# A change to a kernel

A Trainium2 kernel in raw Bass. Each change is traced through the code before it is run; then its result is given, and at the end why.

## The inputs

From the reference program:

~~~python
D_MODEL = 1024
BATCH = 1
SEQ = 256
DEPTH = 2
N_A_LAYERS = (DEPTH + 1) // 2
N_B_LAYERS = DEPTH // 2
DIFF_HEAD_DIM = 64
DIFF_V_DIM = 2 * DIFF_HEAD_DIM
DIFF_HEADS = D_MODEL // DIFF_V_DIM
MOBA_HEAD_DIM = 64
MOBA_HEADS = D_MODEL // MOBA_HEAD_DIM
MOBA_BLOCK = 256
MOBA_TOPK = 3
D_FF = 4 * D_MODEL
REL_BUCKETS = 32
REL_MAX_DIST = 128
REL_HEADS = 2 * DIFF_HEADS
Q_BLOCK = 128
DEEPNORM_ALPHA = (2 * DEPTH) ** 0.25
DEEPNORM_BETA = (8 * DEPTH) ** -0.25
LN_EPS = 1e-5
DEPTH_2 = 1
EPS = 1e-6
NEG_INF = -1e30
FORCE_SCORE = 1e9
ROPE_THETA = 500000.0
A_HEADS = 8
A_KV_HEADS = 2
A_HEAD_DIM = 64
A_ROPE_DIM = A_HEAD_DIM // 4
CMP_LEN = 32
CMP_STRIDE = 16
CMP_HIDDEN = 256
SLC_LEN = 64
SLC_TOPK = 16
WINDOW = 512
A_WIDTH = A_HEADS * A_HEAD_DIM
A_KV_WIDTH = A_KV_HEADS * A_HEAD_DIM
B_HEADS = 8
Q_LORA = 256
KV_LORA = 128
B_NOPE = 64
B_ROPE = 32
B_V = 64
B_QK = B_NOPE + B_ROPE
B_WIDTH = B_HEADS * B_V
MIX_WIDTH = A_WIDTH + B_WIDTH
IN_WIDTH = sum(IN_SIZES)
P_HEADS = 8
def setup_inputs(seed=0):
    out = dict(first_inputs(seed))
    for name, value in second_inputs(seed + 1).items():
        if name != "x":
            out[name + "_2"] = value
    return out
def setup_inputs(seed=0):
    import zlib
    import numpy as np
    out = dict(_drawn_inputs(seed))
    spreads = {}
    factors = {'lam_a': 8.0,
     'subln_a': 8.0,
     'norm1_gain_2': 3.508,
     'nsa_q_gain_2': 8.0,
     'nsa_kc_gain_2': 8.0,
     'nsa_ks_gain_2': 8.0,
     'nsa_kw_gain_2': 8.0,
     'mla_q_lora_gain_2': 8.0,
     'mla_kv_lora_gain_2': 6.851,
     'mla_q_gain_2': 8.0,
     'mla_k_gain_2': 8.0,
     'out_gain_a_2': 5.706,
     'out_gain_b_2': 5.029,
     'norm2_gain_2': 8.0,
     'peer_w_q_2': 5.319,
     'peer_sub_keys_2': 5.234,
     'peer_u_2': 5.833,
     'peer_v_2': 5.228}
    for name, (base, spread) in spreads.items():
        noise = np.random.default_rng([zlib.crc32(name.encode()), seed]).standard_normal(out[name].shape)
        drawn = base * np.exp(spread * noise) if base else spread * noise
        out[name] = __import__('jax').numpy.asarray(drawn.astype(out[name].dtype))
    for name, factor in factors.items():
        out[name] = (out[name] * factor).astype(out[name].dtype)
    return out
~~~

## The kernel

This version passes the check below. Parts that the changes do not touch are left out, as marked.

~~~python
from contextlib import ExitStack, contextmanager
import math
import numpy as np
import concourse.bass as bass
from concourse import mybir
F32 = mybir.dt.float32
F32R = mybir.dt.float32r
U32 = mybir.dt.uint32
I32 = mybir.dt.int32
ALU = mybir.AluOpType
ACT = mybir.ActivationFunctionType
X = mybir.AxisListType.X
P = 128
D = 1024
S = 256
NT = S // P
NB = D // P
HALF = 512
HEADS = 16
HD = 64
# ... lines 21 to 65 left out
    count = np.broadcast_to(np.arange(TOPK), (P, TOPK))
    return np.concatenate([np.eye(P), causal, cmp_mask.reshape(P, -1), row_seen, count],
                          axis=1).astype(np.float32)
CO_ID, CO_CAUSAL, CO_CMP, CO_SEEN, CO_COUNT, CO_END = np.cumsum(
# ... lines 70 to 77 left out
    def take(self, name, n=1):
        self.skip(name, n)
        return self.seen[name] if self.trip is None else self.trip * self.per[name] + self.seen[name]
    @contextmanager
    def loop(self, trips, **per):
        before = dict(self.seen)
# ... lines 84 to 97 left out
def build(nc, T, out):
    with ExitStack() as ctx:
        sems = {}
        def sem(name):
            if name not in sems:
                sems[name] = ctx.enter_context(nc.semaphore(name))
            return sems[name]
        def sb(name, shape, dt=F32):
            return ctx.enter_context(nc.sbuf_tensor(name, shape, dt))
        const = sb("const", [P, CO_END])
        ident = const[:, CO_ID:CO_CAUSAL]
# ... lines 109 to 113 left out
        nat = sb("nat", [P, NT, D])
        with ExitStack() as over:
            def split(name, shape, dt=F32R):
                return over.enter_context(nc.sbuf_tensor(name, shape, dt))
            w_split = [[split("w0_high", [P, 2048]), split("w0_low", [P, 2048])]]
            act_low = split("act_low", [P, 2, HALF])
            act_sq = split("act_sq", [P, 2, HALF], F32)
            split("pad_to_sco_end", [P, 7280 - 6144], F32)
            w_split.append([split("w1_high", [P, 2048]), split("w1_low", [P, 2048])])
            hT_low = split("hT_low", [P, NB, S])
            hT_high = split("hT_high", [P, NB, S])
            act_high = split("act_high", [P, 2, HALF])
        with ExitStack() as over:
            hT_low_qkv = split("hT_low_qkv", [P, NB, S])
# ... lines 128 to 133 stand in the diff
            uv_mk = split("uv_mk", [P, 2, 2048], F32)
            split("pad_to_relu", [P, 16496 - 13424], F32)
            uv_gain = split("uv_gain", [P, 2, 2048], F32)
        with ExitStack() as over:
            split("pad_to_arena", [P, 30088], F32)
            split_u = split("split_u", [P, 8192])
            split_v = split("split_v", [P, 8192])
        proj = sb("proj", [P, NT, C_END])
        prob = sb("prob", [P, 2, 2, 384])
# ... lines 143 to 239 left out
        pairs = flat_sco[:, 1024:1280]
# ... lines 241 to 254 left out
        ps = [ctx.enter_context(nc.psum_tensor(f"ps{i}", [P, HALF], F32)) for i in range(8)]
# ... lines 256 to 266 left out
        def _(sp):
# ... lines 268 to 270 left out
            def chunk(dst, *srcs, landed=None):
                slot = turn[0] % 4
                turn[0] += 1
                load(ring, slot, f"ring{slot}", dst, *srcs, landed=landed and f"{landed}{slot}_landed")
            def load(where, slot, name, dst, *srcs, landed=None):
                if used.get(name):
                    sp.wait_ge(sem(name + "_used"), count.take(name + "_used"))
                used[name] = True
                for n, src in enumerate(srcs):
                    sp.dma_start(dst(where[:, slot, :], n), src).then_inc(sem(landed or name + "_landed"), 16)
# ... lines 281 to 300 left out
            def mlp_chunks(layer):
                up, down = T["w_up"][layer], T["w_down"][layer]
# ... lines 303 to 332 left out
            for j in range(8):
# ... lines 334 to 338 left out
                slot = turn[0] % 4
# ... lines 340 to 352 left out
            for j, name in enumerate(("flow_landed", "x_landed", "const_landed", "raw1_landed")):
                slot = turn[0] % 4
# ... lines 355 to 368 left out
        def _(pe):
            count = Count(pe)
            turn = [0]
            def landed(name):
                pe.wait_ge(sem(name + "_landed"), count.take(name + "_landed", 16))
            def slot_of_turn():
                slot = turn[0] % 4
# ... lines 376 to 381 stand in the diff
                        pe.wait_ge(sem(ready), count.take(ready))
                    for c in range(NB):
                        last = pe.transpose(ps[4 + c // 2][:, (c % 2) * S + t * P:(c % 2) * S + t * P + P],
                                            src[:, t, c * P:(c + 1) * P], ident)
                        if t == NT - 1 and c % 2:
                            last.then_inc(sem("turned_s" if split else "turned_v" if c < 4 else "turned_a"), 1)
# ... lines 388 to 390 left out
            def project(b, part, reverse=False):
                pe.wait_ge(sem(f"qk_split{part}"), count.take(f"qk_split{part}"))
                if part == 1:
                    pe.sem_inc(sem(f"qk{b}_used"), 1)
                for c in range(NB):
                    turned = [x[:, c, :] for x in (hT_high, hT_low_qkv)]
                    if reverse:
                        turned = [tokens_reversed(x) for x in turned]
                    last = product(ps[4 + part][:, 0:S], [x[:, c * P:(c + 1) * P] for x in qk_split[part]],
                                   turned, start=(c == 0), stop=(c == NB - 1))
                last.then_inc(sem("proj_ready"), 1)
            def values():
                for c in range(NB):
                    if c % 2 == 0:
                        pe.wait_ge(sem("hT_split"), count.take("hT_split"))
                    pe.wait_ge(sem(f"w{c % 2}_split"), count.take(f"w{c % 2}_split"))
                    if c % 2:
                        pe.sem_inc(sem(f"ring{c // 2}_used"), 1)
# ... lines 409 to 414 left out
                    if c < NB - 4:
                        last.then_inc(sem(f"w{c % 2}_used"), 1)
# ... lines 417 to 424 left out
            def turn_tile(src, t):
                pe.wait_ge(sem("h_ready"), count.take("h_ready"))
                for c in range(NB):
                    last = pe.transpose(ps[4 + 2 * t + c // 4][:, (c % 4) * P:(c % 4 + 1) * P], src[:, t, c * P:(c + 1) * P],
                                        ident)
                    if c % 4 == 3:
                        last.then_inc(sem("turned_s"), 1)
            def values_by_tile():
                turn_tile(h, 0)
                pe.wait_ge(sem("hT_split"), count.take("hT_split"))
                for c in range(4):
                    pe.wait_ge(sem(f"w{c % 2}_split"), count.take(f"w{c % 2}_split"))
                    if c % 2:
                        pe.sem_inc(sem(f"ring{c // 2}_used"), 1)
# ... lines 439 to 442 left out
                pe.wait_ge(sem("hT_split"), count.take("hT_split", 2))
                for c in range(4):
                    for k in (2, 3):
                        last = value_product(1, c, k)
                    if c:
                        last.then_inc(sem(("", "qk0_used", "w0_used", "w1_used")[c]), 1)
                pe.wait_ge(sem("hT_split"), count.take("hT_split"))
                for c in range(4, NB):
                    pe.wait_ge(sem(f"w{c % 2}_split"), count.take(f"w{c % 2}_split"))
                    if c % 2:
                        pe.sem_inc(sem(f"ring{c // 2}_used"), 1)
# ... lines 454 to 466 left out
            def turn_probs(b):
                for m in range(2):
                    pe.wait_ge(sem("probs_ready"), count.take("probs_ready", 2))
                    for k in range(3):
                        last = pe.transpose(ps[2 + m][:, k * P:(k + 1) * P], prob[:, b, m, k * P:(k + 1) * P], ident)
# ... lines 472 to 481 left out
                last.then_inc(sem("weighed"), 1)
            def attend_block(f, b, dv, more=True):
                pe.wait_ge(sem("qkT_ready"), count.take("qkT_ready", 2))
# ... lines 485 to 490 stand in the diff
                weigh(b, lambda m, t: val[:, t, bass.ds(f * P + (m * 64 if dv == 64 else 0), dv)], dv)
            def attention_layer(dv, first=False):
                if first:
# ... lines 494 to 496 left out
                project(0, 0, reverse=True)
# ... lines 498 to 500 left out
                with count.loop(3, qk_split0=2, qk_split1=2, qkT_ready=4, probs_ready=8, probT_v=2, probT_a=2) as i:
                    for b in range(2):
                        attend_block(i * 2 + b, b, dv)
# ... lines 504 to 510 stand in the diff
                pe.matmul(dst, a[0], b[0], start=start, stop=False, skip_group_check=True)
# ... lines 512 to 520 stand in the diff
                        c = 2 * j + cc
                        if n < 2 and j == 3:
                            take_half(j % 2, n, slot)
# ... lines 524 to 531 stand in the diff
                        last.then_inc(sem(f"w{j % 2}_used"), 1)
                pe.wait_ge(sem("acc_ready"), count.take("acc_ready", 4))
                pe.sem_inc(sem("w1_used"), 1)
            def up(b, first=False, pair=1):
                for fb in range(2):
                    for c in range(NB):
                        if first and fb == 0 and c % 2 == 0:
                            pe.wait_ge(sem("hT_split"), count.take("hT_split"))
                        if fb == 0 and c % 4 == 0:
                            take_half(pair, c // 4, 2 * b)
                        at = c * 256 + fb * P
                        last = product(ps[4 + b][:, fb * S:(fb + 1) * S], [x[:, at:at + P] for x in w_split[pair]],
                                       [x[:, c, :] for x in (hT_high, hT_low)], start=(c == 0), stop=(c == NB - 1))
                last.then_inc(sem("up_ready"), 1)
            def down_product(b, fb, k, first=False, final=False):
                at = fb * S + (k // 2) * P
                cut = slice((k % 2) * HALF, (k % 2 + 1) * HALF)
                w = (final_high[fb], final_low[fb]) if final else [x[:, fb * D:fb * D + D] for x in w_split[0]]
                last = product(ps[k][:, :], [x[:, b, at:at + P] for x in (act_high, act_low)], [x[:, cut] for x in w],
                               start=(first and fb == 0), stop=(final and fb == 1))
# ... lines 552 to 554 left out
            def down(b, first=False):
# ... lines 556 to 560 left out
                last.then_inc(sem("w0_used"), 1)
            def last_downs():
                pe.wait_ge(sem("act_ready"), count.take("act_ready"))
                for fb in range(2):
                    take_half(0, fb, 1)
# ... lines 566 to 569 left out
                for fb in range(2):
                    take_half(1, fb, 3)
# ... lines 572 to 577 left out
                last.then_inc(sem("w0_used"), 1)
                for k in (2, 3):
                    for fb in range(2):
                        down_product(1, fb, k, final=True)
                pe.wait_ge(sem("acc_ready"), count.take("acc_ready", 4))
# ... lines 583 to 589 stand in the diff
                down(1)
                up(1)
                with count.loop((N_CHUNK - 4) // 2, w0_split=4, w1_split=4, act_ready=2):
                    down(0)
                    up(0)
                    down(1)
                    up(1)
# ... lines 597 to 605 left out
            def key_scores(j):
                pe.wait_ge(sem("pq_ready"), count.take("pq_ready", 4))
                pe.sem_inc(sem(f"ring{PEER_SLOT}_used"), 1)
# ... lines 609 to 668 left out
            def turn_out(n, bank):
                half, t = divmod(n, NT)
                pe.wait_ge(sem("nat_ready"), count.take("nat_ready"))
# ... lines 672 to 674 left out
                last.then_inc(sem("turned_s"), 1)
            def out_product(k, c):
                t = k // 2
                cut = slice((k % 2) * HALF, (k % 2 + 1) * HALF)
# ... lines 679 to 686 left out
            def out_and_first_choice():
                pe.wait_ge(sem("hT_split"), count.take("hT_split"))
                pe.wait_ge(sem("w0_split"), count.take("w0_split", 4))
# ... lines 690 to 695 left out
                pe.wait_ge(sem("hT_split"), count.take("hT_split", 2))
                pe.wait_ge(sem("w0_split"), count.take("w0_split", 2))
# ... lines 698 to 720 left out
                pe.wait_ge(sem("hT_split"), count.take("hT_split"))
# ... lines 722 to 729 left out
            def peer():
# ... lines 731 to 733 left out
                pe.sem_inc(sem(f"ring{PEER_SLOT}_used"), 1)
# ... lines 735 to 756 left out
            def hybrid_attention():
# ... lines 758 to 765 left out
                def take_in(c, half):
                    name = w_in_names[c]
                    pe.wait_ge(sem(name + "_split"), count.take(name + "_split"))
                    if half:
                        pe.sem_inc(sem(f"ring{c % 4}_used"), 1)
                turn_tile(h, 0)
                pe.wait_ge(sem("hT_split"), count.take("hT_split"))
# ... lines 773 to 779 left out
                pe.wait_ge(sem("hT_split"), count.take("hT_split", 3))
                for c in range(NB):
# ... lines 782 to 785 left out
                    if c < 5:
                        last.then_inc(sem(w_in_names[c] + "_used"), 1)
                pe.wait_ge(sem("a_side_done"), count.take("a_side_done", 4))
                pe.sem_inc(sem("w1_used"), 1)
# ... lines 790 to 833 left out
                for slot in slots:
                    pe.sem_inc(sem(f"ring{slot}_used"), 1)
                turn[0] += 2
                pe.wait_ge(sem("hidden_ready"), count.take("hidden_ready"))
                pe.transpose(ps[4][:, P:2 * P], hidden_rows, ident).then_inc(sem("hidden_done"), 1)
# ... lines 839 to 845 left out
                pe.wait_ge(sem("nat_ready"), count.take("nat_ready"))
# ... lines 847 to 857 left out
                pe.transpose(ps[5][:, P:P + 30], kc_twice, ident[0:30, 0:30]).then_inc(sem("kc_turned"), 1)
# ... lines 859 to 902 left out
            pe.wait_ge(sem("bias_in_landed"), count.take("bias_in_landed", 32))
            pe.wait_ge(sem("relb_set"), count.take("relb_set"))
            pe.matmul(ps[0][0:HEADS, 0:384], relb_sb, bucket_sb, start=True, stop=True).then_inc(sem("bias_rows_ready"), 1)
            pe.wait_ge(sem("const_landed"), count.take("const_landed", 16))
# ... lines 907 to 918 stand in the diff
            hybrid_attention()
            out_and_first_choice()
            peer()
        @block.scalar
        def _(sc):
# ... lines 924 to 928 left out
                        .then_inc(sem("hT_a"), 1)
            def take_tile(t):
                for c in range(2, 4):
                    sc.wait_ge(sem("turned_a"), count.take("turned_a"))
# ... lines 933 to 952 stand in the diff
            def take_tile_high(t):
                for n in range(2):
                    sc.wait_ge(sem("turned_s"), count.take("turned_s"))
                    sc.activation(hT_high[:, 4 * n:4 * n + 4, t * P:(t + 1) * P],
                                  ps[4 + 2 * t + n][:, :].rearrange("p (c s) -> p c s", c=4), ACT.Copy)\
                        .then_inc(sem("hT_high"), 1)
            def v_high(layer, c, free=None):
                if c % 2 == 0:
                    sc.wait_ge(sem(f"raw{c // 2}_landed"), count.take(f"raw{c // 2}_landed", 16))
                if free:
                    sc.wait_ge(sem(free), count.take(free))
                sc.activation(v_parts[layer][c][0], ring[:, c // 2, (c % 2) * D:(c % 2 + 1) * D], ACT.Copy)\
                    .then_inc(sem("w_high"), 1)
            def qk_high(b, part):
                if part == 0:
                    sc.wait_ge(sem(f"qk{b}_landed"), count.take(f"qk{b}_landed", 16))
                sc.activation(qk_split[part][0][:, :], qkring[:, b, part * D:(part + 1) * D], ACT.Copy)\
                    .then_inc(sem("w_high"), 1)
# ... lines 971 to 995 left out
            def exps(b):
                for m in range(2):
                    for t, (a, z) in enumerate(((0, P), (P, 384))):
                        sc.wait_ge(sem("sco_ready"), count.take("sco_ready"))
                        sc.activation(prob[:, b, m, a:z], sco[:, b, m, a:z], ACT.Exp, bias=peak[:, b, m, t:t + 1],
                                      scale=-1.0, accum_out=total[:, b, m, t:t + 1]).then_inc(sem("probs_ready"), 1)
            def take_probT():
                sc.wait_ge(sem("probT_a_turned"), count.take("probT_a_turned"))
                sc.activation(probT[:, 1, :], ps[3][:, 0:384], ACT.Copy).then_inc(sem("probT_a"), 1)
            def take_projection(b, part):
                sc.wait_ge(sem("proj_ready"), count.take("proj_ready"))
                sc.activation(qkT[:, b, part, :], ps[4 + part][:, 0:S], ACT.Copy,
                              scale=-(HD ** -0.5) if part == 0 else 1.0).then_inc(sem("qkT_ready"), 1)
            def attend_block(b, more=True, split=True):
                exps(b)
                if more:
                    take_projection(1 - b, 0)
                if split:
                    qk_high(b, 0)
                take_probT()
                if more:
                    take_projection(1 - b, 1)
                if split:
                    qk_high(b, 1)
            def attention_layer(first=False):
# ... lines 1021 to 1032 left out
                else:
# ... lines 1034 to 1036 left out
                    v_high(1, 3, "w1_used")
# ... lines 1038 to 1040 left out
                    v_high(1, 6, "w1_used")
                    v_high(1, 7, "w0_used")
# ... lines 1043 to 1048 left out
                take_projection(0, 0)
                qk_high(1, 0)
                take_projection(0, 1)
                qk_high(1, 1)
# ... lines 1053 to 1071 stand in the diff
                split_high(2, 1, "w1_used")
                def step(b, more=True, first=False):
                    if first:
                        split_high(2 * b + 1, 0, "up_ready")
                    elif more:
                        split_high(2 - 2 * b, 1, "up_ready")
# ... lines 1078 to 1083 left out
                    if more and not first:
                        split_high(2 * b + 1, 0, "w0_used")
                step(0, first=True)
                with count.loop(N_CHUNK // 2 - 1, up_ready=2, relu_ready=2, w0_used=2, raw0_landed=16, raw1_landed=16,
# ... lines 1088 to 1104 left out
            def turned_high(n, bank):
                half, t = divmod(n, NT)
                sc.wait_ge(sem("turned_s"), count.take("turned_s"))
                sc.activation(hT_high[:, 4 * half:4 * half + 4, t * P:(t + 1) * P],
                              ps[bank][:, :].rearrange("p (c s) -> p c s", c=4), ACT.Copy).then_inc(sem("hT_high"), 1)
# ... lines 1110 to 1114 left out
            def out_and_first_choice():
# ... lines 1116 to 1126 left out
                for n, bank in enumerate((4, 5, 0, 1)):
                    at = slice(2 * P + n * HALF, min(2 * P + (n + 1) * HALF, 2048))
                    sc.wait_ge(sem("keys_turned"), count.take("keys_turned"))
                    sc.activation(keysT[:, at], ps[bank][:, 0:at.stop - at.start], ACT.Copy).then_inc(sem("keysT_ready"), 1)
# ... lines 1131 to 1181 left out
            def hybrid_attention():
# ... lines 1183 to 1246 left out
                def take_low_rank(n, bank):
                    sc.wait_ge(sem("m_turned_a"), count.take("m_turned_a"))
                    sc.activation((mqT, mkT)[n % 2][:, 2 * (n // 2):2 * (n // 2) + 2, :],
                                  ps[bank][0:QK, :].rearrange("p (h s) -> p h s", h=2), ACT.Copy).then_inc(sem("mT_a"), 1)
# ... lines 1251 to 1268 left out
            def in_high(c, free=None):
                sc.wait_ge(sem(f"raw{c % 4}_landed"), count.take(f"raw{c % 4}_landed", 16))
                if free:
                    sc.wait_ge(sem(free), count.take(free))
                for a, z in ((0, D), (D, C_END)):
                    sc.activation(w_in_pairs[w_in_place[c]][0][:, a:z], ring[:, c % 4, a:z], ACT.Copy, scale=gain1_turned[:, c:c + 1])\
                        .then_inc(sem("w_high"), 1)
# ... lines 1276 to 1294 left out
        def _(po):
# ... lines 1296 to 1309 left out
            def power(dst, src, ready, done):
                po.wait_ge(sem(ready), count.take(ready))
# ... lines 1312 to 1339 left out
            for dst, src in loads:
                po.dma_start(dst, src, allow_slow_non_contiguous=True).then_inc(sem("small_landed"), 16)
# ... lines 1342 to 1344 left out
            for dst, src in ((wide_gain[:, 1, 0:HALF], "out_gain_a_2"),
                             (wide_gain[:, 1, HALF:D], "out_gain_b_2"), (wide_gain[:, 2, :], "norm2_gain_2")):
                po.dma_start(dst, to_partitions(T[src][0])).then_inc(sem("gains_landed"), 16)
# ... lines 1348 to 1375 left out
            def rope(x):
# ... lines 1377 to 1386 left out
                po.sem_inc(sem("mqk_ready"), 1)
# ... lines 1388 to 1391 left out
            def split_out(j, slot, landed, between=lambda cc: None):
                po.wait_ge(sem(landed), count.take(landed, 16))
                for cc in range(2):
                    po.tensor_copy(w_out_high[j][cc], ring[:, slot, cc * D:(cc + 1) * D]).then_inc(sem("rope_step"), 1)
# ... lines 1396 to 1399 left out
                    po.sem_inc(sem("w0_split"), 1)
# ... lines 1401 to 1416 left out
            po.sem_inc(sem("ring2_used"), 1)
# ... lines 1418 to 1423 left out
            def alone():
                po.sem_inc(sem("gathers_due"), 1)
            def gather(t, k):
                po.indirect_dma_start(slots[k], None, T["peer_uv"],
                                      bass.IndirectOffsetOnAxis(ap=expert[:, 16 * t + k:16 * t + k + 1], axis=0))\
                    .then_inc(sem(f"uv{k}_landed"), 16)
# ... lines 1430 to 1464 left out
        def _(ve):
# ... lines 1466 to 1472 left out
                    ve.tensor_copy(hT[:, 2 * c:2 * c + 2, :], ps[4 + c][:, :].rearrange("p (c s) -> p c s", c=2))\
                        .then_inc(sem("hT_v"), 1)
            def take_rows(t, bank):
                ve.wait_ge(sem("turned_v"), count.take("turned_v"))
# ... lines 1477 to 1487 stand in the diff
                    else:
                        src = src.rearrange("p (c s) -> p c s", c=2)
                    ve.tensor_tensor(dst, src, high, ALU.subtract).then_inc(sem("hT_split"), 1)
            def split_low(slot, pair, width=2048):
                for half in range(2):
                    ve.wait_ge(sem("w_high"), count.take("w_high"))
# ... lines 1494 to 1500 stand in the diff
                    part = slice(4 * n, 4 * n + 4)
                    ve.tensor_tensor(low[:, part, t * P:(t + 1) * P], ps[4 + 2 * t + n][:, :].rearrange("p (c s) -> p c s", c=4),
                                     hT_high[:, part, t * P:(t + 1) * P].bitcast(F32), ALU.subtract).then_inc(sem("hT_split"), 1)
            def v_low(layer, c):
                ve.wait_ge(sem("w_high"), count.take("w_high"))
                high, low = v_parts[layer][c]
                ve.tensor_tensor(low, ring[:, c // 2, (c % 2) * D:(c % 2 + 1) * D], high.bitcast(F32), ALU.subtract)\
                    .then_inc(sem(f"w{c % 2}_split"), 1)
            def qk_low(b, part):
                ve.wait_ge(sem("w_high"), count.take("w_high"))
# ... lines 1511 to 1525 left out
            def take_probT(b):
                ve.wait_ge(sem("probT_v_turned"), count.take("probT_v_turned"))
                ve.tensor_copy(probT[:, 0, :], ps[2][:, 0:384]).then_inc(sem("probT_v"), 1)
# ... lines 1529 to 1562 left out
            def attend_block(f, b, finish, first=False, split=True):
                add_rel_bias(b, f)
                if first:
                    take_probT(b)
                else:
                    finish(f - 1, 1 - b, lambda: take_probT(b))
                if split:
                    qk_low(b, 0)
                    qk_low(b, 1)
            def attention_layer(finish):
# ... lines 1573 to 1580 left out
                else:
                    v_low(1, 1)
                    layer_norm_by_tile(1, meanwhile=[lambda: take_tile_low(0, hT_low_qkv), lambda: v_low(1, 2)])
                    v_low(1, 3)
                    take_tile_low(1, hT_low_qkv)
# ... lines 1586 to 1592 left out
                count.skip("acc_ready", 2)
                qk_low(1, 0)
                qk_low(1, 1)
                if finish is differential:
# ... lines 1597 to 1602 stand in the diff
                    ve.wait_ge(sem("acc_ready"), count.take("acc_ready"))
                    part = h[:, t, k * HALF:(k + 1) * HALF]
                    then(ve.tensor_tensor(part, part, ps[2 * t + k][:, :], ALU.add))
                    ve.sem_inc(sem("h_ready"), 1)
                ve.sem_inc(sem("norm_due"), 1)
# ... lines 1608 to 1612 left out
            def mean(t):
# ... lines 1614 to 1616 left out
                ve.sem_inc(sem("mean_known"), 1)
            def centre(s, t):
                then(ve.scalar_tensor_tensor(out=nat[:, t, :], in0=h[:, t, :], scalar=neg_mean[:, t:t + 1],
# ... lines 1620 to 1637 left out
            def layer_norm_by_tile(s, meanwhile):
# ... lines 1639 to 1645 left out
                for part in meanwhile:
                    part()
                mean(1)
                centre(s, 1)
# ... lines 1650 to 1661 stand in the diff
                def step(b, more=True, first=False):
                    if first:
                        split_low(2 * b + 1, 0)
                    elif more:
                        split_low(2 - 2 * b, 1)
                    else:
                        for half in range(2):
                            ve.wait_ge(sem("w_high"), count.take("w_high"))
# ... lines 1670 to 1676 left out
                    if more and not first:
                        split_low(2 * b + 1, 0)
# ... lines 1679 to 1690 left out
            def wide_scale(t, gain):
                ve.wait_ge(sem("rms_ready"), count.take("rms_ready"))
                ve.scalar_tensor_tensor(out=nat[:, t, :], in0=h[:, t, :], scalar=ms_out[:, t:t + 1],
                                        in1=wide_gain[:, gain, :], op0=ALU.mult, op1=ALU.mult)\
                    .then_inc(sem("nat_ready"), 1)
            def in_low(c, halves=range(2)):
                high, low = w_in_pairs[w_in_place[c]]
                for half in halves:
                    a, z = ((0, D), (D, C_END))[half]
                    ve.wait_ge(sem("w_high"), count.take("w_high"))
                    ve.scalar_tensor_tensor(out=low[:, a:z], in0=ring[:, c % 4, a:z], scalar=gain1_turned[:, c:c + 1],
                                            in1=high[:, a:z].bitcast(F32), op0=ALU.mult, op1=ALU.subtract)\
                        .then_inc(sem(w_in_names[c] + "_split"), 1)
# ... lines 1704 to 1729 left out
            def hybrid_attention():
# ... lines 1731 to 1751 left out
                ve.sem_inc(sem("flow_x0_ready"), 2)
# ... lines 1753 to 1785 left out
                ve.sem_inc(sem("nat_ready"), 1)
                ve.sem_inc(sem("attention_done"), 1)
# ... lines 1788 to 1854 left out
                def finish(u, b, tiles=range(NT)):
# ... lines 1856 to 1858 left out
                    for m in range(2):
                        for t in tiles:
                            src = ps[6 + b][:, (2 * m + t) * HD:(2 * m + t + 1) * HD]
                            at = (0 if u < 8 else HALF) + (2 * f + m) * HD
                            dst = nat[:, t, at:at + HD]
# ... lines 1864 to 1869 left out
                def out_scale(n):
# ... lines 1871 to 1873 left out
                    ve.scalar_tensor_tensor(out=part, in0=part, scalar=ms_out[:, n:n + 1],
                                            in1=wide_gain[:, 1, half * HALF:(half + 1) * HALF], op0=ALU.mult,
                                            op1=ALU.mult).then_inc(sem("nat_ready"), 1)
                for u in range(2, 14):
# ... lines 1878 to 1885 left out
                    if u == 9:
                        ve.sem_inc(sem("norm_due"), 2)
                def turned_low(n, bank):
                    half, t = divmod(n, NT)
                    part = (slice(4 * half, 4 * half + 4), slice(t * P, (t + 1) * P))
                    ve.wait_ge(sem("hT_high"), count.take("hT_high"))
                    ve.tensor_tensor(hT_low[:, part[0], part[1]], ps[bank][:, :].rearrange("p (c s) -> p c s", c=4),
                                     hT_high[:, part[0], part[1]].bitcast(F32), ALU.subtract).then_inc(sem("hT_split"), 1)
                def last_low(cc):
                    ve.wait_ge(sem("w_high"), count.take("w_high"))
# ... lines 1896 to 1898 left out
                for t in range(NT):
                    finish(11, 1, (t,))
                    ve.sem_inc(sem("norm_due"), 1)
# ... lines 1902 to 1922 left out
            def first_key_scores(t):
# ... lines 1924 to 1926 left out
                ve.sem_inc(sem("key_scores_taken"), 1)
            def first_eights(t):
                if t == 0:
# ... lines 1930 to 1935 left out
                    ve.sem_inc(sem("key_scores_taken"), 1)
# ... lines 1937 to 1960 left out
            def best_pairs():
                settle()
                ve.max(top[:, 0:8], pairs).then_inc(sem("v_chain"), 1)
# ... lines 1964 to 1966 left out
                ve.match_replace(pairs_left, top[:, 0:8], pairs, -3e38).then_inc(sem("v_chain"), 1)
# ... lines 1968 to 1986 left out
            def name_experts(t):
                then(ve.scalar_tensor_tensor(out=expert[:, 16 * t:16 * t + 16], in0=picked[:, 0:16],
                                             scalar=float(N_KEYS), in1=picked[:, 16:32], op0=ALU.mult, op1=ALU.add))
                ve.sem_inc(sem("experts_ready"), 1)
            def first_names(a, side):
# ... lines 1992 to 2010 left out
                ve.sem_inc(sem("experts_ready"), 1)
            def first_choice():
# ... lines 2013 to 2039 left out
                ve.sem_inc(sem("key_scores_taken"), 1)
# ... lines 2041 to 2061 left out
            def dot(t, k):
                ve.wait_ge(sem(f"uv{k}_landed"), count.take(f"uv{k}_landed", 16))
# ... lines 2064 to 2125 left out
            def peer():
                ve.memset(zeros, 0.0)
                then(ve.memset(ones, 1.0))
                ve.sem_inc(sem("peer_set"), 1)
# ... lines 2130 to 2143 left out
                with count.loop(P_HEADS - 2, gate_w_ready=2, gelu_ready=8, rms_ready=1, key_scores_done=1,
                            peer_sq_done=1, v_chain=CHOOSE_STEPS, **per):
                    unit(0, more=True)
# ... lines 2147 to 2157 left out
                                             in1=lam_exp[:, 0:1], op0=ALU.add, op1=ALU.subtract))
                ve.wait_ge(sem("subln_landed"), count.take("subln_landed", 16))
                then(ve.tensor_scalar(subln, subln, 1.0 - LAM_INIT, None, ALU.mult))
            ve.wait_ge(sem("bias_in_landed"), count.take("bias_in_landed", 32))
# ... lines 2162 to 2171 stand in the diff
            in_low(0)
            layer_norm_by_tile(3, meanwhile=[lambda: in_low(1, (0,)), lambda: take_tile_low(0), lambda: in_low(1, (1,))])
            ve.sem_inc(sem("norm_due"), 2)
            in_low(2)
# ... lines 2176 to 2189 left out
    arrays.update(peer_uv=np.concatenate([peer_u, peer_v], axis=1),
                  peer_wq=np.ascontiguousarray(peer_w_q.reshape(NB, P, P_HEADS, 256).transpose(2, 1, 0, 3)
                                               .reshape(P_HEADS, P, 2048)))
# ... lines 2193 to 2198 left out
    arrays.update(v_a=by_chunk(w_in_a[:, 2 * D:]), qk_a=by_head_pair(w_in_a[:, :D], w_in_a[:, D:2 * D]),
                  v_b=by_chunk(w_kv[:, D:]), qk_b=by_head_pair(w_q, w_kv[:, :D]))
    arrays.update(const=shape_constants(), buckets=bucket_table(), freqs=rope_frequencies())
# ... lines 2202 to 2208 left out
~~~

## The check

Each version is built for the chip and then run in the instruction-level simulator with its race detector on. The run must end, and the outputs must be finite and agree with the reference within bounds. A version can fail by a data race, a semaphore race, a deadlock, NaN or inf, wrong values, a read of memory that it has not written, or a refusal by the build. The simulator fills memory that was never written with NaN and refuses most reads of bytes that still belong to an earlier tile.

## Change 1, to the kernel above

~~~diff
--- before.py
+++ after.py
@@ -128,6 +128,9 @@
             v_split = [[split(f"v{n}_{part}", [P, D]) for part in ("high", "low")] for n in range(2)]
             split("pad_to_hT", [P, 15472 - 6144], F32)
             qk_split = [[split(f"{name}_{part}", [P, D]) for part in ("high", "low")] for name in "qk"]
+        with ExitStack() as over:
+            split("pad_to_early", [P, 2048], F32)
+            w_split.append([split("early_high", [P, 2048]), split("early_low", [P, 2048])])
         with ExitStack() as over:
             uv_proj = split("uv_proj", [P, 2048], F32)
             split("pad_to_mkT", [P, 9328 - 2048], F32)
@@ -376,6 +379,12 @@
                 turn[0] += 1
                 landed(f"ring{slot}")
                 return slot
+            def turn_pair(j, bank):
+                for cc in range(2):
+                    for t in range(NT):
+                        last = pe.transpose(ps[bank][:, cc * S + t * P:cc * S + t * P + P],
+                                            nat[:, t, (2 * j + cc) * P:(2 * j + cc + 1) * P], ident)
+                last.then_inc(sem("turned_s"), 1)
             def turn_over(src, ready=None, split=False):
                 for t in range(NT):
                     if ready:
@@ -485,6 +494,10 @@
                 scores(lambda m: qkT[64 * m:64 * m + 64, b, 0, :], lambda m: qkT[64 * m:64 * m + 64, b, 1, :], (0, 1))
                 if more:
                     project(1 - b, 0, reverse=True)
+                else:
+                    pe.wait_ge(sem("nat_ready"), count.take("nat_ready"))
+                    turn_pair(0, 4)
+                    turn_pair(1, 5)
                 turn_probs(b)
                 if more:
                     project(1 - b, 1)
@@ -504,7 +517,7 @@
                 attend_block(6, 0, dv)
                 attend_block(7, 1, dv, more=False)
             def take_half(pair, half, slot):
-                pe.wait_ge(sem(f"w{pair}_split"), count.take(f"w{pair}_split"))
+                pe.wait_ge(sem(f"w{pair % 2}_split"), count.take(f"w{pair % 2}_split"))
                 if half:
                     pe.sem_inc(sem(f"ring{slot}_used"), 1)
             def product(dst, a, b, start, stop):
@@ -512,9 +525,15 @@
                 pe.matmul(dst, a[0], b[1], start=False, stop=False, skip_group_check=True)
                 return pe.matmul(dst, a[1], b[0], start=False, stop=stop, skip_group_check=True)
             def split_natural():
+                pe.wait_ge(sem("hT_split"), count.take("hT_split"))
+                turn_pair(2, 4)
                 for j in range(4):
                     slot = (turn[0] + j) % 4
-                    pe.wait_ge(sem("hT_split"), count.take("hT_split"))
+                    if j:
+                        pe.wait_ge(sem("hT_split"), count.take("hT_split"))
+                    if j == 2:
+                        pe.wait_ge(sem("nat_ready"), count.take("nat_ready"))
+                        turn_pair(3, 6)
                     order = [(cc, k) for k in range(4) for cc in range(2)] if j == 3 else \
                             [(cc, k) for cc in range(2) for k in range(4)]
                     for n, (cc, k) in enumerate(order):
@@ -524,8 +543,9 @@
                         elif n % 4 == 0 and j < 3:
                             take_half(j % 2, n // 4, slot)
                         cut = slice(cc * D + (k % 2) * HALF, cc * D + (k % 2 + 1) * HALF)
-                        last = product(ps[k][:, :], [x[:, c, (k // 2) * P:(k // 2) * P + P] for x in (hT_high, hT_low)],
-                                       [x[:, cut] for x in w_split[j % 2]], start=(c == 0), stop=(c == NB - 1))
+                        last = product(ps[k][:, :],
+                                       [x[:, c, (k // 2) * P:(k // 2) * P + P] for x in (hT_high, hT_low_qkv)],
+                                       [x[:, cut] for x in w_split[(2, 1)[j % 2]]], start=(c == 0), stop=(c == NB - 1))
                         if c == NB - 1:
                             last.then_inc(sem("acc_ready"), 1)
                     if j < 3:
@@ -583,7 +603,7 @@
                 pe.sem_inc(sem("w1_used"), 1)
                 pe.sem_inc(sem("mlp_done"), 1)
             def mlp():
-                up(0, first=True, pair=0)
+                up(0, first=True, pair=2)
                 up(1)
                 down(0, first=True)
                 up(0)
@@ -907,12 +927,10 @@
             pe.wait_ge(sem("x_landed"), count.take("x_landed", 32))
             turn_over(h, split=True)
             attention_layer(P, first=True)
-            turn_over(nat, ready="nat_ready", split=True)
             split_natural()
             turn_over(h, ready="h_ready", split=True)
             mlp()
             attention_layer(HD)
-            turn_over(nat, ready="nat_ready", split=True)
             split_natural()
             turn_over(h, ready="h_ready", split=True)
             mlp()
@@ -933,20 +951,21 @@
                     sc.activation(hT[:, 2 * c:2 * c + 2, t * P:(t + 1) * P],
                                   ps[(4, 0)[t] + c][:, 0:S].rearrange("p (c s) -> p c s", c=2), ACT.Copy)\
                         .then_inc(sem("hT_a"), 1)
-            def take_turned_high(reverse=False):
-                for c in range(4):
+            def take_turned_high(reverse=False, pairs=range(4)):
+                for c in pairs:
                     sc.wait_ge(sem("turned_s"), count.take("turned_s"))
-                    dst, src = hT_high[:, 2 * c:2 * c + 2, :], ps[4 + c][:, :]
+                    dst, src = hT_high[:, 2 * c:2 * c + 2, :], ps[(4, 5, 4, 6)[c] if reverse else 4 + c][:, :]
                     if reverse:
                         dst, src = spread(dst, (S, 2), (P, NT), (1, P)), tokens_reversed(src, (S, 2))
                     else:
                         src = src.rearrange("p (c s) -> p c s", c=2)
                     sc.activation(dst, src, ACT.Copy).then_inc(sem("hT_high"), 1)
-            def split_high(slot, pair, free=None, width=2048):
-                sc.wait_ge(sem(f"raw{slot}_landed"), count.take(f"raw{slot}_landed", 16))
+            def split_high(slot, pair, free=None, width=2048, halves=range(2)):
+                if 0 in halves:
+                    sc.wait_ge(sem(f"raw{slot}_landed"), count.take(f"raw{slot}_landed", 16))
                 if free:
                     sc.wait_ge(sem(free), count.take(free))
-                for half in range(2):
+                for half in halves:
                     part = slice(half * D, min((half + 1) * D, width))
                     sc.activation(w_split[pair][0][:, part], ring[:, slot, part], ACT.Copy)\
                         .then_inc(sem("w_high"), 1)
@@ -1053,19 +1072,28 @@
                 with count.loop(3, sco_ready=8, proj_ready=4, probT_a_turned=2, qk0_landed=16, qk1_landed=16):
                     attend_block(0)
                     attend_block(1)
-                attend_block(0, split=False)
-                attend_block(1, more=False, split=False)
+                exps(0)
+                take_projection(1, 0)
+                split_high(0, 2, halves=(0,))
+                take_probT()
+                split_high(0, 2, halves=(1,))
+                take_projection(1, 1)
+                sc.wait_ge(sem("qk_split1"), count.take("qk_split1", 8))
+                split_high(1, 1, halves=(0,))
+                exps(1)
+                take_turned_high(reverse=True, pairs=(0, 1))
+                take_probT()
+                split_high(1, 1, halves=(1,))
             def final_split():
                 sc.wait_ge(sem("raw3_landed"), count.take("raw3_landed", 16))
                 for half in range(2):
                     sc.activation(final_high[half], ring[:, 3, half * D:(half + 1) * D], ACT.Copy).then_inc(sem("w_high"), 1)
             def out_and_mlp():
-                split_high(0, 0)
-                split_high(1, 1)
-                take_turned_high(reverse=True)
-                split_high(2, 0, "w0_used")
+                take_turned_high(reverse=True, pairs=(2,))
+                split_high(2, 2, "w0_used")
+                take_turned_high(reverse=True, pairs=(3,))
                 split_high(3, 1, "w1_used")
-                split_high(0, 0, "w0_used")
+                split_high(0, 2, "w0_used")
                 count.skip("acc_ready", 4)
                 layer_norm()
                 take_turned_high()
@@ -1477,11 +1505,12 @@
                 ve.tensor_tensor(hT_first[:, 0:4, :] if t == 0 else hT[:, 0:4, P:S],
                                  ps[bank][:, :].rearrange("p (c s) -> p c s", c=4), spread(gain2_turned, (1, 4), (0, P)),
                                  ALU.mult).then_inc(sem("hT_v"), 1)
-            def take_turned_low(low=hT_low, reverse=False):
-                for c in range(4):
+            def take_turned_low(low=hT_low, reverse=False, pairs=range(4)):
+                for c in pairs:
                     ve.wait_ge(sem("hT_high"), count.take("hT_high"))
                     part = slice(2 * c, 2 * c + 2)
-                    dst, src, high = low[:, part, :], ps[4 + c][:, :], hT_high[:, part, :].bitcast(F32)
+                    bank = (4, 5, 4, 6)[c] if reverse else 4 + c
+                    dst, src, high = low[:, part, :], ps[bank][:, :], hT_high[:, part, :].bitcast(F32)
                     if reverse:
                         dst, high = (spread(x, (S, 2), (P, NT), (1, P)) for x in (dst, high))
                         src = tokens_reversed(src, (S, 2))
@@ -1494,7 +1523,7 @@
                     part = slice(half * D, min((half + 1) * D, width))
                     ve.tensor_tensor(w_split[pair][1][:, part], ring[:, slot, part],
                                      w_split[pair][0][:, part].bitcast(F32), ALU.subtract)\
-                        .then_inc(sem(f"w{pair}_split"), 1)
+                        .then_inc(sem(f"w{pair % 2}_split"), 1)
             def take_tile_low(t, low=hT_low):
                 for n in range(2):
                     ve.wait_ge(sem("hT_high"), count.take("hT_high"))
@@ -1597,6 +1626,11 @@
                     ve.wait_ge(sem("rel_rows_moved"), count.take("rel_rows_moved", 32))
                 for f in range(8):
                     attend_block(f, f % 2, finish, first=(f == 0), split=(f < 6))
+                    if f == 6:
+                        ve.sem_inc(sem("nat_ready"), 1)
+                        split_low(0, 2)
+                take_turned_low(hT_low_qkv, reverse=True, pairs=(0, 1))
+                split_low(1, 1)
                 finish(7, 1)
             def add_out(t):
                 for k in range(2):
@@ -1650,12 +1684,11 @@
                 then(scale(s, 1))
                 ve.sem_inc(sem("h_ready"), 1)
             def out_and_mlp(s):
-                split_low(0, 0)
-                split_low(1, 1)
-                take_turned_low(reverse=True)
-                split_low(2, 0)
+                take_turned_low(hT_low_qkv, reverse=True, pairs=(2,))
+                split_low(2, 2)
+                take_turned_low(hT_low_qkv, reverse=True, pairs=(3,))
                 split_low(3, 1)
-                split_low(0, 0)
+                split_low(0, 2)
                 layer_norm(s)
                 take_turned_low()
                 split_low(2, 1)
@@ -2162,10 +2195,10 @@
             then(ve.tensor_scalar(relb_sb[0:32, :], relb_sb[0:32, :], -1.0, None, ALU.mult))
             ve.memset(relb_sb[32:33, :], BIG).then_inc(sem("relb_set"), 1)
             attention_layer(differential)
-            ve.sem_inc(sem("nat_ready"), 2)
+            ve.sem_inc(sem("nat_ready"), 1)
             out_and_mlp(0)
             attention_layer(plain)
-            ve.sem_inc(sem("nat_ready"), 2)
+            ve.sem_inc(sem("nat_ready"), 1)
             out_and_mlp(2)
             ve.wait_ge(sem("small_landed"), count.take("small_landed", 16 * N_SMALL))
             ve.wait_ge(sem("gains_landed"), count.take("gains_landed", 48))
~~~

### Trace

1. Hunks in order.
- Overlay: `w_split[2]` = `early_high`, `early_low`, `[P, 2048]` each, after a 2048-word pad.
- PE `turn_pair(j, bank)`: transposes of `nat` into a bank, one `turned_s`.
- PE last attention block: waits `nat_ready`, turns pairs 0 and 1 into banks 4 and 5.
- `take_half`: semaphore name by `pair % 2`.
- `split_natural`: pair 2 into bank 4, pair 3 into bank 6; reads `hT_low_qkv` and `w_split[2]`/`[1]`.
- `mlp`: first `up` uses pair 2. The two full `turn_over(nat, ...)` calls go.
- ACT: `take_turned_high` and `split_high` gain `pairs`/`halves`; the tail of attention is written out with early splits; `out_and_mlp` shrinks.
- DVE: matching `take_turned_low`; `split_low` signals `w{pair % 2}_split`; `nat_ready` and `split_low(0, 2)` after f = 6; pairs 0, 1 and `split_low(1, 1)` before `finish(7, 1)`; `nat_ready` goes from 2 to 1 at each end.

2. Bank contents. Does `turn_pair(0, 4)` overwrite a projection still being read? Block 7 begins with `pe.wait_ge(sem("qkT_ready"), count.take("qkT_ready", 2))`, and ACT raises `qkT_ready` on its reads of `ps[4]` and `ps[5]`. Both banks are drained. Pair 2 reuses bank 4 only after PE's `hT_split` wait, raised by DVE's subtract, which itself follows ACT's read through `hT_high`. Pair 3 goes to bank 6 after the second `nat_ready`, which DVE raises after `finish(7, 1)`; `finish(6, 0)`, the reader of `ps[6]`, ran inside f = 7.

3. Contents of `nat`. Pairs 0, 1, 2 are columns 0..767, units f = 0..5 at 128 columns each. At f = 6, `finish(5, 1, ...)` has run before `ve.sem_inc(sem("nat_ready"), 1)`. Whether that standalone increment follows completion depends on settling inside differential or plain finish, whose lines are left out. Pair 3 holds units 6 and 7 and uses the later signal. Two signals per layer, two takes: counts match.

4. Counts of `w_high` and `hT_high`. ACT raises `w_high` for slot 0 halves 0, 1, then slot 1 halves 0, 1. DVE takes two in `split_low(0, 2)` and two in `split_low(1, 1)`. ACT raises `hT_high` for pairs 0, 1, then 2, 3; DVE takes them in that order. `raw0_landed` and `raw1_landed` are taken once each, at half 0.

5. Can the tail hang? DVE at f = 6 waits for the second `w_high`, which ACT posts after `take_probT()`. That needs PE's `turn_probs(0)`, which needs only ACT's `exps(0)`. PE's `nat_ready` wait in block 7 is met before `split_low` starts. ACT's `qk_split1` wait is met by DVE's work through f = 5. No cycle appears.

6. Bytes under the new buffer. The overlays begin after `nat`, and once their stack closes, `proj` and then `prob` are placed from the same base. `early_high` is words 2048..4095 and `early_low` is words 4096..6143. `proj` takes `2 * C_END` words. `for a, z in ((0, D), (D, C_END))` makes `C_END` more than 1024, so `prob` starts above word 2048. The pad name `pad_to_sco_end` puts the end of `sco` at 7280; `sco`, indexed `[b, m, 0:384]`, holds 1536 words, and `prob` is 2·2·384 = 1536. So `prob` ends at or before 5744 if it precedes `sco`. All of `prob` therefore lies inside the early pair.

7. Finer placement. The section widths implied by the constants are 512 + 6·128 + 24 + 256 + 128 + 32 = 1720, giving `proj` 0..3439 and `prob` 3440..4975, with `prob[:, 1]` at 4208..4975. Then 7280 − 1536 − 4976 = 768 words remain before `sco`, exactly the size of `probT` as indexed (2 × 384). The allocation line is left out, but the arithmetic places `probT` at 4976..5743 and `sco` at 5744..7279.

8. Does the early write meet live data on ACT? `split_high(0, 2, halves=(0,))` writes 2048..3071, inside `proj`. Half 1 writes 3072..4095, over `prob[:, 0]`, but only after `take_probT()` waited for PE's turned probabilities. Closed for `early_high`.

9. DVE at f = 6. `attend_block(6, 0, ...)` ends its `finish(5, 1, lambda: take_probT(b))`, where `ve.tensor_copy(probT[:, 0, :], ps[2][:, 0:384])` raises `probT_v` for block 6. Then `split_low(0, 2)` half 0 waits only `w_high`, which ACT posts before its own `take_probT()`, and writes 4096..5119. That covers `probT[:, 0, 0:144]`. Half 1 writes 5120..6143, covering the rest of `probT` and the start of `sco`.

10. Is PE finished with block 6's `probT`? PE's `weigh(0, ...)` consumes it and raises `weighed`. DVE looks at block 6's result only in `finish(6, 0, ...)` at f = 7, after `split_low`. ACT's half-1 `w_high` follows its copy into `probT[:, 1]`, not PE's read. Nothing orders the DVE write after PE's matmul reads. The architecture page of the Trainium skill states that engines run in parallel and synchronize only through semaphores, so this is an unordered read and write of SBUF.

11. Even without that overlap, block 7 spoils the weights. `exps(1)` writes `prob[:, 1]` at 4208..4975 after `sco_ready` from f = 7, which DVE issues after `split_low(0, 2)`. These are ordered, yet they leave probabilities in `early_low`, which `split_natural` multiplies with `hT_high`. The low weights would be wrong, and the simulator would likely refuse the read, since those bytes then belong to `prob`.

12. Later uses. `up(0, first=True, pair=2)` reads the early pair before `up_ready`; ACT's next split into pair 0 waits `up_ready`. `hT_low_qkv` at 0..2047 does not touch the early pair. Those places close.

13. Weighing. Signals and banks hold; the early buffer lies over live attention storage. The first fault met is DVE's `split_low(0, 2)` against PE's `weigh` of block 6, a race by dependency structure; the overwritten low weights come next. The forecast is a data race, with wrong values as the alternative should `probT` sit elsewhere.

Verdict before the run: it fails with a data race (chance of passing: 8 in 100).

### Result

The version failed with a data race.

~~~text
RaceCondition: Single-core race (core 0)
WRITE(early_low) without proper synchronization with prior op READ(prob) which is PE instruction #579, but this WRITE is only synchronized with PE instructions through #576.
Prior Instruction I-743 :  PE Matmult out=[dt.float32@ps3_set+256:[[512, 128], [1, 128]]] in=[dt.float32@const_set:[[650, 128], [1, 128]], dt.float32@prob_set+640:[[1536, 128], [1, 128]]] start_tensor_calc=True stop_tensor_calc=True is_transpose=True tile_size=(128, 128) tile_position=(0, 0)  update:S[probT_a_turned]++1
Current Instruction I-6199 : DVE TensorTensor wait:S[w_high]>=25 out=[dt.float32r@early_low_set:[[2048, 128], [1, 1024]]] in=[dt.float32@ring_set:[[8192, 128], [1, 1024]], dt.float32@early_high_set:[[2048, 128], [1, 1024]]] op=AluOpType.subtract  update:S[w0_split]++1
~~~

## Trying a fix

DVE's first half of `split_low(0, 2)`, released by `w_high` at 25, writes `early_low` while PE #579, the transpose of `prob_set+640` (`prob[:, 0, 1, 256:384]`) that raises `probT_a_turned`, may still read; DVE is synchronized through #576 only. By the placement in step 7 that read covers words 4080..4207, and `early_low` starts at 4096. Steps 6 and 8 saw the overlap, but step 10 named the neighbouring `probT` read. ACT raises the 25th `w_high` before `take_probT()`, and the added `split_low(0, 2)` at f = 6 sets the fault off. A repair must keep `early_low` unwritten until both blocks are done with `prob`, `probT` and `sco`. Waiting only for #579 would leave step 11's `exps(1)` overwrite. After `finish(7, 1)` all three are dead; the same order serves slot 1.

~~~diff
--- before.py
+++ after.py
@@ -1629,8 +1629,8 @@
                     if f == 6:
                         ve.sem_inc(sem("nat_ready"), 1)
-                        split_low(0, 2)
                 take_turned_low(hT_low_qkv, reverse=True, pairs=(0, 1))
+                finish(7, 1)
+                split_low(0, 2)
                 split_low(1, 1)
-                finish(7, 1)
             def add_out(t):
                 for k in range(2):
~~~

`finish(7, 1)` consumes block 7's weighed result, so PE's reads of `prob` and `probT` and ACT's reads of `sco` precede both low splits. The four `w_high` signals keep their order, and nothing in block 7 needs a low split, so no deadlock should arise. The remaining risk is left-out placement: ACT still writes `early_high` and `w1_high` before attention ends, and attention storage likely unseen there could give a second race or wrong values. Chance of passing: 70 in 100.

The patched version passed the check.

The run confirms that this order clears the reported race and exposes no second fault; the patched version was not run on a chip. The patch cures the fault, giving up both low splits' overlap with attention. Slot 1's moves too, since `w_high` is counted in order. "A repair must keep `early_low` unwritten" is too strong: another placement could also serve. `finish`'s wait is a guess at left-out lines.

## Why change 1 failed

The rule is that a write into overlaid bytes must be ordered after every earlier read and write of those bytes, whichever buffer's name they went by. For block 6 DVE had waited on `probT_v_turned`, which covers the m = 0 transposes; the m = 1 transposes follow, and its `w_high` wait brings no later PE order for half 0.

Before the change, pair 0's low half ended at word 4095, and `split_low(0, 0)` ran in `out_and_mlp`, after `finish(7, 1)`.

The architecture page of the Trainium skill says that engines synchronize only through semaphores and calls unsynced access a real hazard, so the values on a chip could be wrong too (not run).

The trace in hindsight. Steps 6, 9 and 10 decided it: the buffer lies over `prob` and `probT`, and DVE's write has no wait on PE's last reads there. Step 13 is false where it says "The first fault met is DVE's `split_low(0, 2)` against PE's `weigh` of block 6"; the message names a `prob` transpose. Step 9 listed only `probT` for half 0, though by step 7's numbers 4096..4207 is also the tail of `prob[:, 0]`. The message confirms the overlap with `prob`; the exact words in steps 7 and 9 rest on left-out allocations.

The `weigh` race and step 11's overwrite by `exps(1)` are likely real, but no run showed either. In the patched version both low splits come after `finish(7, 1)`. Step 3's doubt about left-out finish lines was not tested by itself, though the patched version, which keeps the `nat_ready` increment at f = 6, passed.

To carry over. When a prefetch moves into storage overlaid on live buffers, list every read and write of every overlaid byte. Check that the new write is ordered after the earlier ones on each engine, and that no later write through the old buffer to the overlaid bytes comes before the new data is used. A wait on one half of a group of PE transposes does not cover the later half.
